# A change to a kernel

A Trainium2 kernel in Tile. Each change is traced through the code before it is run; then its result is given, and at the end why.

## The inputs

From the reference program:

~~~python
D_MODEL = 1024
BATCH = 1
SEQ = 1024
DEPTH = 1
N_MIXERS = 3
RMS_EPS = 1e-6
BLOCK = 128
NEG = -1e30
SWA_HEAD_DIM = 64
SWA_HEADS = D_MODEL // SWA_HEAD_DIM
SWA_KV_HEADS = SWA_HEADS // 8
SWA_GROUP = SWA_HEADS // SWA_KV_HEADS
WINDOW = 128
SB_HEAD_DIM = 64
SB_HEADS = D_MODEL // SB_HEAD_DIM
RET_QK_DIM = 256
RET_HEADS = D_MODEL // RET_QK_DIM
RET_V_DIM = 2 * RET_QK_DIM
D_FF = 4 * D_MODEL
N_A = len(range(0, DEPTH, N_MIXERS))
N_B = len(range(1, DEPTH, N_MIXERS))
N_C = len(range(2, DEPTH, N_MIXERS))
kernel_name = "hybrid_swa_stickbreak_retnet_trunk"
_drawn_inputs = setup_inputs
def setup_inputs(seed: int = 0) -> dict:
    key = jax.random.key(seed)
    ks = jax.random.split(key, 16)
    def dense(k, shape):
        return jax.random.normal(k, shape, jnp.float32) * (shape[-2] ** -0.5)
    def gain(k, shape):
        return 1.0 + 0.02 * jax.random.normal(k, shape, jnp.float32)
    swa_qkv_dim = (SWA_HEADS + 2 * SWA_KV_HEADS) * SWA_HEAD_DIM
    ret_in_dim = 2 * RET_HEADS * RET_QK_DIM + 2 * RET_HEADS * RET_V_DIM
    return {
        "x": jax.random.normal(ks[0], (BATCH, SEQ, D_MODEL), jnp.float32),
        "attn_norm": gain(ks[1], (DEPTH, D_MODEL)),
        "mlp_norm": gain(ks[2], (DEPTH, D_MODEL)),
        "final_norm": gain(ks[3], (D_MODEL,)),
        "swa_w_qkv": dense(ks[4], (N_A, D_MODEL, swa_qkv_dim)),
        "swa_sinks": 0.5 * jax.random.normal(ks[5], (N_A, SWA_HEADS), jnp.float32),
        "swa_w_o": dense(ks[6], (N_A, SWA_HEADS * SWA_HEAD_DIM, D_MODEL)),
        "sb_w_qkv": dense(ks[7], (N_B, D_MODEL, 3 * SB_HEADS * SB_HEAD_DIM)),
        "sb_w_o": dense(ks[8], (N_B, SB_HEADS * SB_HEAD_DIM, D_MODEL)),
        "ret_w_in": dense(ks[9], (N_C, D_MODEL, ret_in_dim)),
        "ret_w_o": dense(ks[10], (N_C, RET_HEADS * RET_V_DIM, D_MODEL)),
        "mlp_w_up": dense(ks[11], (DEPTH, D_MODEL, D_FF)),
        "mlp_w_down": dense(ks[12], (DEPTH, D_FF, D_MODEL)),
    }
def setup_inputs(seed=0):
    import zlib
    import numpy as np
    out = dict(_drawn_inputs(seed))
    spreads = {}
    factors = {'attn_norm': 5.903, 'mlp_norm': 8.462, 'final_norm': 26.979, 'swa_sinks': 82.082}
    for name, (base, spread) in spreads.items():
        noise = np.random.default_rng([zlib.crc32(name.encode()), seed]).standard_normal(out[name].shape)
        drawn = base * np.exp(spread * noise) if base else spread * noise
        out[name] = __import__('jax').numpy.asarray(drawn.astype(out[name].dtype))
    for name, factor in factors.items():
        out[name] = (out[name] * factor).astype(out[name].dtype)
    return out
~~~

## The kernel

This version passes the check below. Parts that the changes do not touch are left out, as marked.

~~~python
import numpy as np
import concourse.bass as bass
import concourse.tile as tile
from concourse import mybir
F32 = mybir.dt.float32
F32R = mybir.dt.float32r
I32 = mybir.dt.int32
AF = mybir.ActivationFunctionType
ALU = mybir.AluOpType
AX = mybir.AxisListType
PSUM = bass.MemoryType.PSUM
P = 128
T = 1024
DM = 1024
KT = DM // P
H = 16
# ... lines 17 to 24 stand in the diff
RATE = 5.05
SCALE = HD ** -0.5
class Ordered:
    def __init__(self, tc, engine):
        self.tc, self.engine, self.ordered, self.prev = tc, engine, False, None
    def __getattr__(self, name):
        method = getattr(self.engine, name)
        def emit(*args, **kw):
            ins = method(*args, **kw)
            if self.ordered and self.prev is not None:
                self.tc.add_manual_dep(
                    ins.ins, self.prev,
                    mybir.DependencyInfo(mybir.DependencyClass.NoSync, mybir.DependencyReason.DATA), reason="order")
            self.prev = ins.ins.name if self.ordered else None
            return ins
        return emit
class Item:
    def __init__(self, first, second):
        self.steps = [first, second] if first else [second]
    def run(self):
        while self.steps:
            self.steps.pop(0)()
def trunk(tc, xT, gains, wqkv, wo, wup, wdn, bias_d, sinks_d, ident_d, mask_d, outT):
    nc = tc.nc
    v, s, g, pe = (Ordered(tc, e) for e in (nc.vector, nc.scalar, nc.gpsimd, nc.tensor))
    const = tc.alloc_tile_pool(name="const", bufs=1)
    big = tc.alloc_tile_pool(name="big", bufs=1)
    pmm = tc.alloc_tile_pool(name="pmm", bufs=2, space=PSUM)
    def atile(dt, name):
        return big.tile([P, 1024], dt, tag="A", name=name, bufs=16)
    def qtile(dt, name):
        return big.tile([P, 1024], dt, tag="Q", name=name, bufs=8)
    def otile(dt, name):
        return big.tile([P, 1024], dt, tag="O", name=name, bufs=6)
    def wtile(dt, name):
        return big.tile([P, 1024], dt, tag="W", name=name, bufs=6)
    def rtile(name):
        return big.tile([P, 1024], F32, tag="R", name=name, bufs=3)
    def mmtile(name):
        return pmm.tile([P, 512], F32, tag="mm", name=name)
    ident = const.tile([P, P], F32, name="ident")
    ones = const.tile([P, P], F32, name="ones")
    mask = const.tile([P, P], I32, name="mask")
    gn = const.tile([P, 3, KT], F32, name="gn")
    sinks = const.tile([P, KT, 4], F32, name="sinks")
    rq = const.tile([P, NB], F32, name="rq")
    eps = const.tile([P, 1], F32, name="eps")
    v.memset(ones, 1.0)
    v.memset(eps, EPS)
    def mm(out, lhsT, rhs, start, stop, **kw):
        pe.matmul(out, lhsT=lhsT, rhs=rhs, start=start, stop=stop, **kw)
    def tr(out, in_):
        pe.transpose(out, in_, ident)
    def wsplit(raw, hi, lo, sl):
        s.copy(hi[:, sl], raw[:, sl])
        v.tensor_tensor(lo[:, sl], raw[:, sl], hi[:, sl].bitcast(F32), op=ALU.subtract)
    def wload(src, alloc, name):
        raw = rtile(f"{name}_r")
        nc.sync.dma_start(raw, src)
        hi = alloc(F32R, f"{name}_h")
        lo = alloc(F32R, f"{name}_l")
        wsplit(raw, hi, lo, slice(0, 1024))
        return hi, lo
    def mm3(ps, w, x, sl, first, last):
        wh, wl = w
        xh, xl = x
        mm(ps, wh, xh[:, sl], first, False)
        mm(ps, wh, xl[:, sl], False, False)
        mm(ps, wl, xh[:, sl], False, last)
    def wsl(w, i):
        return w[0][:, i * P:(i + 1) * P], w[1][:, i * P:(i + 1) * P]
    def colsum(ps, sq, n, first, last):
        for b in range(n):
            mm(ps[:, b:b + 1], sq[:, b * P:(b + 1) * P], ones[:, 0:1], first and b == 0, last and b == n - 1,
               skip_group_check=True)
    def rstd(ps, n, name):
        st = const.tile([P, 4, NB], F32, tag="st", name=f"{name}_st", bufs=3)
        var, y0, b_, y = (st[:, i, 0:n] for i in range(4))
        s.activation(y, ps[:, 0:n], AF.Sqrt, bias=eps, scale=1.0 / DM)
        v.tensor_scalar(var, ps[:, 0:n], 1.0 / DM, EPS, op0=ALU.mult, op1=ALU.add)
        v.reciprocal(y0, y)
        v.tensor_tensor(b_, y0, y0, op=ALU.mult)
        v.scalar_tensor_tensor(b_, b_, -0.5, var, op0=ALU.mult, op1=ALU.mult)
        v.scalar_tensor_tensor(y, b_, 1.5, y0, op0=ALU.add, op1=ALU.mult)
        return y
    def diag(rn, b0, n, dg):
        v.tensor_tensor(dg[:, 0:n * P].rearrange("p (b c) -> p b c", b=n), ident.unsqueeze(1).to_broadcast([P, n, P]),
                        rn[:, b0:b0 + n].unsqueeze(2).to_broadcast([P, n, P]), op=ALU.mult)
    def bcast(n, ps, dg):
        mm(ps[:, 0:n * P], ones, dg[:, 0:n * P], True, True)
    att = tc.alloc_tile_pool(name="att", bufs=1)
    patt = tc.alloc_tile_pool(name="patt", bufs=1, space=PSUM)
    pe.ordered = True
    s.activation(rq, ones[:, 0:NB], AF.Square)
    warm = patt.tile([P, 512], F32, tag="pt", name="warm")
    for i in range(WARM):
        mm(warm[:, 0:P], ones, ones, True, True)
# ... lines 122 to 124 left out
    psk = patt.tile([P, 4, 256], F32, tag="S", name="psk", bufs=2)
    psv = patt.tile([P, 4, 256], F32, tag="S", name="psv", bufs=2)
    psk = psk.rearrange("p a b -> p (a b)")
    psv = psv.rearrange("p a b -> p (a b)")
    ssq, rbc = otile(F32, "ssq"), otile(F32, "rbc")
    HALVES = (slice(0, 512), slice(512, 1024))
    wkv = [(rtile(f"{n}_r"), wtile(F32R, f"{n}_h"), wtile(F32R, f"{n}_l")) for n in ("wk", "wv")]
    def kvpart(i, sl):
        raw, hi, lo = wkv[i]
        nc.sync.dma_start(raw[:, sl], wqkv[8 + i][:, sl])
        wsplit(raw, hi, lo, sl)
    xr = [qtile(F32, f"xr{k}") for k in range(KT)]
    sqs = {0: ssq}
    def squares(k):
        if k:
            sqs[k] = big.tile([P, 1024], F32, tag="PP", name=f"sq{k}", bufs=4)
        s.activation(sqs[k], xr[k], AF.Square)
        if 0 < k < 5:
            g.tensor_tensor(ssq, ssq, sqs[k], op=ALU.add)
        if k > 5:
            v.tensor_tensor(sqs[5], sqs[5], sqs[k], op=ALU.add)
        if k == KT - 1:
            v.tensor_tensor(ssq, ssq, sqs[5], op=ALU.add)
    n1_ps = small("pt", "n1_ps")
    rn = None
    for k in range(KT):
        xh = atile(F32R, f"xh{k}")
        xl = atile(F32R, f"xl{k}")
        for sl in HALVES if k == 0 else (slice(0, 1024),):
            nc.sync.dma_start(xr[k][:, sl], xT[:, k, sl])
            if k == 0 and sl.start == 0:
                nc.sync.dma_start(gn, gains)
                kvpart(0, slice(0, 256))
            s.activation(xh[:, sl], xr[k][:, sl], AF.Copy, scale=gn[:, 0, k:k + 1])
            v.scalar_tensor_tensor(xl[:, sl], xr[k][:, sl], gn[:, 0, k:k + 1], xh[:, sl].bitcast(F32),
                                   op0=ALU.mult, op1=ALU.subtract)
        for ka, sl in ((1, slice(256, 512)), (2, slice(512, 1024))):
            if k == ka:
                kvpart(0, sl)
                kvpart(1, sl)
        if k == 0:
            kvpart(1, slice(0, 256))
# ... lines 167 to 172 left out
        xg.append((xh, xl))
        if k == KT - 1:
            squares(k - 1)
            squares(k)
        for ps, w in ((psk, wkv[0]), (psv, wkv[1])):
            for sl in HALVES:
                mm3(ps[:, sl], wsl(w[1:], k), xg[k], sl, k == 0, k == KT - 1)
            if k == KT - 1 and rn is None:
                colsum(n1_ps, ssq, NB, True, True)
                rn = rstd(n1_ps, NB, "n1")
    qst, o_t, live, wts = {}, {}, {}, {}
# ... lines 184 to 186 left out
    jobs = [("q", m) for m in range(KT)] + [("o", mp) for mp in range(4)]
    def item(queue, first, second):
        it = Item(first, second)
        queue.append(it)
        return it
    def misc(n, any_=True):
        while later:
            it = later.pop(0)
            if it.steps:
                it.steps.pop(0)()
        while n and (evq or (any_ and prq)):
            it = (evq or prq).pop(0)
            if it.steps:
                it.steps.pop(0)()
                later.append(it)
# ... lines 202 to 205 left out
    def prepare(j):
# ... lines 207 to 209 left out
        raw = rtile(f"w{j}_r")
        nc.sync.dma_start(raw, wqkv[m] if kind == "q" else wo[0, m])
        hi, lo = wtile(F32R, f"w{j}_h"), wtile(F32R, f"w{j}_l")
        wts[j] = (hi, lo, [item(
            prq, lambda sl=sl: s.copy(hi[:, sl], raw[:, sl]),
            lambda sl=sl: v.tensor_tensor(lo[:, sl], raw[:, sl], hi[:, sl].bitcast(F32), op=ALU.subtract))
            for sl in HALVES])
    halves_out = []
    def fill_steps():
        for j, (kind, m) in enumerate(jobs):
            if kind == "q":
# ... lines 221 to 223 left out
                a, b = qtile(F32R, f"qa{m}"), qtile(F32R, f"qb{m}")
                qst[m] = (a, b, [])
            else:
                prepare(j + 1)
                if m == 0:
                    for i in range(KT):
                        hm = atile(F32, f"h{i}")
                        nc.sync.dma_start(hm, xT[:, i])
                        h.append(hm)
            hi, lo, its = wts[j]
            flush(its)
            groups = [(m, hf, KT) for hf in range(2)] if kind == "q" else [
                (2 * m + mi, hf, 4) for mi in range(2) for hf in range(2)]
            for mo, hf, nk in groups:
                if len(halves_out) > 1:
                    flush(halves_out.pop(0))
                ps = mmtile(f"f{j}_{mo}_{hf}")
                sl = HALVES[hf]
                for k in range(nk):
                    if kind == "q":
                        w, x = wsl((hi, lo), k), xg[k]
                    else:
                        w, x = wsl((hi, lo), (mo % 2) * 4 + k), o_t[k]
                    mm3(ps, w, x, sl, k == 0, k == nk - 1)
                    if k < nk - 1:
                        yield
                if kind == "q":
                    def hi_part(ps=ps, sl=sl, a=a, b=b):
                        s.copy(a[0:64, sl], ps[0:64])
                        s.copy(b[64:128, sl], ps[64:128])
                    def lo_part(ps=ps, sl=sl, a=a, b=b):
                        v.tensor_tensor(a[64:128, sl], ps[0:64], a[0:64, sl].bitcast(F32), op=ALU.subtract)
                        v.tensor_tensor(b[0:64, sl], ps[64:128], b[64:128, sl].bitcast(F32), op=ALU.subtract)
                    its = [item(evq, hi_part, lo_part)]
                    qst[m][2].append(its)
                else:
                    its = [item(evq, None, lambda ps=ps, sl=sl, mo=mo: v.tensor_tensor(
                        h[mo][:, sl], ps, h[mo][:, sl], op=ALU.add))]
                halves_out.append(its)
                yield
    filler = fill_steps()
    def fill(n):
        for _ in range(n):
            if next(filler, 0) == 0:
                return False
        return True
    def u_sinks(u):
        pr, b = divmod(u, 4)
        if b == 0:
            bias = att.tile([P, 2, P], F32, tag="bias", name=f"bias{pr}", bufs=2)
            nc.sync.dma_start(bias, bias_d[pr])
            live["bias", pr] = bias
        t = att.tile([P, 4, P + 1], F32, tag="t", name=f"t{u}", bufs=4)
        sm = att.tile([P, 3, 4], F32, tag="sm", name=f"sm{u}", bufs=4)
# ... lines 278 to 281 left out
    def u_scores(u):
        pr, b = divmod(u, 4)
        kg = pr // 4
        S = patt.tile([P, 4, 256], F32, tag="S", name=f"S{u}", bufs=2)
# ... lines 286 to 288 left out
        for bl in range(2):
            n = 2 * b + bl
            k0 = max(n - 1, 0) * P
            for hd in range(2):
                q = qst[pr][hd][:, n * P:(n + 1) * P]
                i = 2 * bl + hd
                mm(S[:, i], q, KH[kg][:, k0:k0 + 256], True, False)
                mm(S[:, i], q, KL[kg][:, k0:k0 + 256], False, True)
    def u_take(u):
        b = u % 4
        S, tm = live["S", u], live["t", u][:, :, 0:P]
        if b:
            s.copy(tm, S[:, :, 0:P])
            v.copy_predicated(tm, mask_b, S[:, :, P:2 * P])
        else:
            s.copy(tm[:, 2:4], S[:, 2:4, 0:P])
            v.copy_predicated(tm[:, 0:2], mask_b[:, 0:2], S[:, 0:2, 0:P])
            v.copy_predicated(tm[:, 2:4], mask_b[:, 2:4], S[:, 2:4, P:2 * P])
    def u_bias(u):
        pr, b = divmod(u, 4)
        tm = live["t", u][:, :, 0:P]
        for bl in range(2):
            n = 2 * b + bl
            v.scalar_tensor_tensor(tm[:, 2 * bl:2 * bl + 2], tm[:, 2 * bl:2 * bl + 2], rq[:, n:n + 1],
                                   live["bias", pr], op0=ALU.mult, op1=ALU.add)
    def u_max(u):
        v.tensor_reduce(live["sm", u][:, 0], live["t", u], axis=AX.X, op=ALU.max, negate=True)
# ... lines 316 to 319 left out
    def u_norm(u):
        tm, sm = live["t", u][:, :, 0:P], live["sm", u]
        v.reciprocal(sm[:, 2], sm[:, 1])
        g.tensor_tensor(tm, tm, sm[:, 2].unsqueeze(2).to_broadcast([P, 4, P]), op=ALU.mult)
# ... lines 324 to 329 left out
    def u_split(u):
        pt = live["pt", u]
        hl = att.tile([P, 2, 512], F32R, tag="hl", name=f"hl{u}", bufs=2)
        live["hl", u] = hl
        s.copy(hl[:, 0], pt)
        v.tensor_tensor(hl[:, 1], pt, hl[:, 0].bitcast(F32), op=ALU.subtract)
    def u_masks(u):
        hl = live["hl", u]
        cp = []
        for nm_, co, op_ in (("cur", 1, ALU.is_ge), ("prv", -1, ALU.is_gt)):
            m_ = big.tile([P, 1024], F32R, tag="PP", name=f"{nm_}{u}", bufs=4).rearrange("p (a c) -> p a c", a=2)
            g.affine_select(out=m_.rearrange("p a (h q) -> p (a h) q", h=4),
                            in_=hl.bitcast(F32).rearrange("p a (h q) -> p (a h) q", h=4),
                            pattern=[[0, 8], [co, P]], compare_op=op_, fill=0.0,
                            base=0, channel_multiplier=-co)
            cp.append(m_)
        live["cp", u] = cp
    def u_values(u):
# ... lines 348 to 358 left out
        for i, (bl, n, m_, x) in enumerate(terms):
            mm(pv[:, bl].rearrange("p h q -> p (h q)"), VV[n][:, kg].rearrange("p a d -> p (a d)"),
               m_[:, x, bl * 256:bl * 256 + 256], i == 0, i == len(terms) - 1, skip_group_check=True)
    def u_low(u):
        pv = live["pv", u]
        c = att.tile([P, 256], F32, tag="c", name=f"c{u}", bufs=2).rearrange("p (a q) -> p a q", a=2)
        live["c", u] = c
        s.copy(c[0:64], pv[64:128, :, 0])
        s.copy(c[64:128], pv[0:64, :, 1])
    def u_sum(u):
        pv, c = live["pv", u], live["c", u]
        for hd in range(2):
            rows = slice(hd * 64, hd * 64 + 64)
            v.tensor_tensor(c[rows], pv[rows, :, hd], c[rows], op=ALU.add)
    def u_high(u):
        pr, b = divmod(u, 4)
        if b == 0:
            alloc = otile if pr < 3 else ktile if pr == 3 else wtile if pr == 4 else atile
            o_t[pr] = (alloc(F32R, f"oh{pr}"), alloc(F32R, f"ol{pr}"))
        s.copy(o_t[pr][0][:, b * 256:b * 256 + 256], live["c", u].rearrange("p a q -> p (a q)"))
    def u_rest(u):
        pr, b = divmod(u, 4)
        hi, lo = (x[:, b * 256:b * 256 + 256] for x in o_t[pr])
        v.tensor_tensor(lo, live["c", u].rearrange("p a q -> p (a q)"), hi.bitcast(F32), op=ALU.subtract)
    def ktile(dt, name):
        return big.tile([P, 1024], dt, tag="K", name=name, bufs=4)
# ... lines 385 to 387 left out
    dg1 = [otile(F32, f"dg1_{hf}") for hf in range(2)]
    for hf in range(2):
        diag(rn, hf * 4, 4, dg1[hf])
    v.tensor_scalar(rq, rn, SCALE, None, op0=ALU.mult)
    kf, vT = otile(F32, "kf"), otile(F32, "vT")
    s.copy(vT, psv)
    fill(Q0)
    for hf in range(2):
        ps = small(("pv", "pt")[hf], f"n1_{hf}")
        bcast(4, ps, dg1[hf])
        s.copy(rbc[:, HALVES[hf]], ps)
        v.tensor_tensor(kf[:, HALVES[hf]], psk[:, HALVES[hf]], rbc[:, HALVES[hf]], op=ALU.mult)
    def kprep(kg, queue):
        kh = big.tile([P, 1024], F32R, tag="K", name=f"kh{kg}", bufs=4)
        kl = big.tile([P, 1024], F32R, tag="K", name=f"kl{kg}", bufs=4)
        src = slice(kg * 64, kg * 64 + 64)
        oth = slice(64 - kg * 64, 128 - kg * 64)
        def one(sl):
            s.copy(kh[src, sl], kf[src, sl])
            s.copy(kh[oth, sl], kh[src, sl].bitcast(F32))
        def two(sl):
            v.tensor_tensor(kl[src, sl], kf[src, sl], kh[src, sl].bitcast(F32), op=ALU.subtract)
            v.tensor_copy(kl[oth, sl], kl[src, sl].bitcast(F32))
        KH.append(kh)
        KL.append(kl)
        return [item(queue, lambda sl=sl: one(sl), lambda sl=sl: two(sl)) for sl in HALVES]
    def vprep(n):
        ps = small(("pt", "pv")[n % 2], f"vt{n}")
        tr(ps[:, 0:P], vT[:, n * P:(n + 1) * P])
        vv = att.tile([P, 2, 2, 64], F32R, name=f"vv{n}")
        pv_ = ps[:, 0:P].rearrange("p (g d) -> p g d", g=2)
        s.activation(vv[:, :, 0], pv_, AF.Copy, scale=rn[:, n:n + 1])
        v.scalar_tensor_tensor(vv[:, :, 1], pv_, rn[:, n:n + 1], vv[:, :, 0].bitcast(F32),
                               op0=ALU.mult, op1=ALU.subtract)
        VV.append(vv)
    flush(kprep(0, []))
    fill(8 - Q0)
    for n in range(NB):
        fill(1)
        misc(1)
        vprep(n)
    NU = 4 * KT
    for u in range(3):
        u_sinks(u)
    kprep(1, prq)
    for e in (v, s, g):
        e.ordered = True
    due = 0.0
    for i in range(-2, NU + 2):
        n3 = [0, 0, 0]
        for x in range(3):
            due += RATE / 3
            n3[x] = int(due)
            due -= n3[x]
        on = lambda u: 0 <= u < NU
        if on(i + 2):
            u_scores(i + 2)
        if on(i - 2):
            u_sum(i - 2)
        if on(i + 1):
            u_exp(i + 1, (0, 1))
        misc(1, False)
        fill(n3[0])
        if on(i + 2):
            u_take(i + 2)
        if on(i - 2):
            u_high(i - 2)
        if on(i + 1):
            u_exp(i + 1, (2, 3))
        if on(i):
            u_transpose(i)
        if on(i - 2):
            u_rest(i - 2)
        if on(i + 2):
            u_bias(i + 2)
        if on(i + 1):
            u_norm(i + 1)
        if on(i):
            u_split(i)
            u_masks(i)
        if on(i + 2):
            u_max(i + 2)
        misc(1)
        fill(n3[1])
        misc(1 + (len(prq) > 2))
        if on(i - 1):
            u_values(i - 1)
            u_low(i - 1)
        misc(1, False)
        fill(n3[2])
        if on(i + 3) and i + 3 > 2:
            u_sinks(i + 3)
    while fill(1):
        misc(1)
# ... lines 482 to 644 stand in the diff
    const.release()
def kernel(**inputs):
    import concourse.bacc as _bacc
    from concourse.bass_utils import run_bass_kernel_spmd as _run
    a = {n: np.asarray(x) for n, x in inputs.items()}
    x = a["x"].reshape(T, DM)
    arrays = {
        "xT": x.T.reshape(KT, P, T).transpose(1, 0, 2),
# ... lines 653 to 660 stand in the diff
    dist = idx[:, None] - idx[None, :]
    dist = np.where(dist >= 0, dist, dist + P).astype(np.float32)
    slopes = np.exp2(np.float32(-8.0) * np.arange(1, H + 1, dtype=np.float32) / np.float32(H))
    bias = -slopes[:, None, None] * dist
    arrays["bias"] = bias.reshape(KT, 2, P, P).transpose(0, 2, 1, 3)
    arrays["ident"] = np.eye(P, dtype=np.float32)
    arrays["mask"] = (idx[None, :] <= idx[:, None]).astype(np.int32)
    arrays = {n: np.ascontiguousarray(x) for n, x in arrays.items()}
    nc = _bacc.Bacc("TRN2", target_bir_lowering=False, num_devices=1, dynamic_dma_scratch_size=1024)
    d = {n: nc.dram_tensor(n, x.shape, mybir.dt.from_np(x.dtype), kind="ExternalInput").ap() for n, x in arrays.items()}
    out = nc.dram_tensor("outT", (P, KT, T), F32, kind="ExternalOutput").ap()
    with tile.TileContext(nc) as tc:
        trunk(tc, d["xT"], d["gains"], d["wqkv"], d["wo"], d["wup"], d["wdn"], d["bias"], d["sinks"],
              d["ident"], d["mask"], out)
    r = _run(nc, [arrays], core_ids=[0])
    return np.ascontiguousarray(r.results[0]["outT"].transpose(2, 1, 0).reshape(1, T, DM))
~~~

## The check

Each version is built for the chip and then run in the instruction-level simulator with its race detector on. The run must end, and the outputs must be finite and agree with the reference within bounds. A version can fail by a data race, a semaphore race, a deadlock, NaN or inf, wrong values, a read of memory that it has not written, or a refusal by the build. The simulator fills memory that was never written with NaN and refuses most reads of bytes that still belong to an earlier tile. Tile gives a tile its slot at its first write; tiles of one tag take their slots in the order in which the code first writes them, while other ready work may be reordered; a deadlock over slots is found when the kernel is built.

## Change 1, to the kernel above

~~~diff
--- before.py
+++ after.py
@@ -17,8 +17,7 @@
 HD = 64
 NB = T // P
 DFF = 4096
-NCH = 8
-FJ = 4
+NG = DFF // (2 * P)
 EPS = 1e-6
 WARM = 9
 Q0 = 4
@@ -482,163 +481,353 @@
     misc(100)
     for e in (v, s, g):
         e.ordered = False
-    def oproj1(done):
-        ws = [wload(wo[1, 0], wtile, "wo1_0")]
-        oo = [o_t[4 + kk] for kk in range(4)]
-        for mp in range(4):
-            w = ws[mp]
-            if mp < 3:
-                ws.append(wload(wo[1, mp + 1], wtile, f"wo1_{mp + 1}"))
-            for m in (2 * mp, 2 * mp + 1):
-                ps = [mmtile(f"o1_{m}_{hf}") for hf in range(2)]
-                for hf in range(2):
-                    for kk in range(4):
-                        mm3(ps[hf], wsl(w, (m % 2) * 4 + kk), oo[kk], HALVES[hf], kk == 0, kk == 3)
-                    v.tensor_tensor(h[m][:, HALVES[hf]], ps[hf], h[m][:, HALVES[hf]], op=ALU.add)
-                done(m)
     patt.release()
     att.release()
     mlp = tc.alloc_tile_pool(name="mlp", bufs=1)
-    pml = tc.alloc_tile_pool(name="pml", bufs=6, space=PSUM)
-    cnt = [0]
-    def bank(name):
-        cnt[0] += 1
-        if cnt[0] % 4 == 0:
+    dram = tc.alloc_tile_pool(name="dram", bufs=1, space=bass.MemoryType.DRAM)
+    pml = tc.alloc_tile_pool(name="pml", bufs=1, space=PSUM)
+    BANKS = {"X": 3, "Z": 1, "Y": 2}
+    def bank(tag, name):
+        if tag == "mm":
             return mmtile(name)
-        return pml.tile([P, 512], F32, tag="mm", name=name)
-    def dtile(dt, name):
-        return mlp.tile([P, 1024], dt, tag="W", name=name, bufs=4)
-    def xtile(dt, name):
-        return mlp.tile([P, 1024], dt, tag="X", name=name, bufs=2)
-    u = []
-    ssq2 = xtile(F32, "ssq2")
-    def norm2(m):
-        alloc = qtile if m < 4 else otile if m < 7 else atile
-        uh, ul = alloc(F32R, f"uh{m}"), alloc(F32R, f"ul{m}")
-        u.append((uh, ul))
-        s.activation(uh, h[m], AF.Copy, scale=gn[:, 1, m:m + 1])
-        v.scalar_tensor_tensor(ul, h[m], gn[:, 1, m:m + 1], uh.bitcast(F32), op0=ALU.mult, op1=ALU.subtract)
-        if m == 0:
-            s.activation(ssq2, h[m], AF.Square)
+        return pml.tile([P, 512], F32, tag=tag, name=name, bufs=BANKS[tag])
+    def pptile(dt, name):
+        return big.tile([P, 1024], dt, tag="PP", name=name, bufs=4)
+    def two(tile_):
+        return tile_.rearrange("p (a c) -> p a c", a=2)
+    def temp(name):
+        return mlp.tile([P, 2, 512], F32, tag="t4", name=name, bufs=6)
+    def sqtile(name):
+        return mlp.tile([P, 512], F32, tag="sq", name=name, bufs=4)
+    def split1(src, alloc, name):
+        t = two(alloc(F32R, name))
+        s.copy(t[:, 0], src)
+        v.tensor_tensor(t[:, 1], src, t[:, 0].bitcast(F32), op=ALU.subtract)
+        return t[:, 0], t[:, 1]
+    def split2(src, alloc, name):
+        hi, lo = two(alloc(F32R, f"{name}_h")), two(alloc(F32R, f"{name}_l"))
+        s.copy(hi, src)
+        v.tensor_tensor(lo, src, hi.bitcast(F32), op=ALU.subtract)
+        return [(hi[:, i], lo[:, i]) for i in range(2)]
+    def mm3b(ps, w, x, c, first, last):
+        (wh, wl), (xh, xl) = w, x
+        c = slice(c * P, c * P + P)
+        mm(ps, wh[:, c], xh, first, False, skip_group_check=True)
+        mm(ps, wh[:, c], xl, False, False, skip_group_check=True)
+        mm(ps, wl[:, c], xh, False, last, skip_group_check=True)
+    hd = dram.tile([KT, P, T], F32, name="hd")
+    hid = dram.tile([7, NG // 2, P, 2, 512], F32, name="hid")
+    stat = {}
+    def stat_sum(hf):
+        ps = bank("Y", f"n2s{hf}")
+        parts = stat.pop(("sq", hf))
+        for i, sq in enumerate(parts):
+            colsum(ps, sq, 4, i == 0, i == len(parts) - 1)
+        rn2 = rstd(ps, 4, f"n2_{hf}")
+        dg = sqtile(f"dg2_{hf}")
+        diag(rn2, 0, 4, dg)
+        stat["dg", hf] = dg
+    def stat_bcast(hf):
+        ps = bank("Y", f"n2b{hf}")
+        bcast(4, ps, stat.pop(("dg", hf)))
+        return ps
+    def square(m, hf):
+        sl = HALVES[hf]
+        sq = sqtile(f"sq2_{m}_{hf}")
+        s.activation(sq, h[m][:, sl], AF.Square)
+        parts = stat.setdefault(("sq", hf), [])
+        if m in (0, 6, 7):
+            parts.append(sq)
         else:
-            sq = xtile(F32, f"sq2_{m}")
-            s.activation(sq, h[m], AF.Square)
-            (g if m < 5 else v).tensor_tensor(ssq2, ssq2, sq, op=ALU.add)
-    oproj1(norm2)
-    rbc2 = mlp.tile([P, 1024], F32, name="rbc2")
-    n2 = {}
-    def colsum2():
-        ps = bank("n2_ps")
-        colsum(ps, ssq2, NB, True, True)
-        rn2 = rstd(ps, NB, "n2")
-        n2["dg"] = [xtile(F32, f"dg2_{hf}") for hf in range(2)]
-        for hf in range(2):
-            diag(rn2, hf * 4, 4, n2["dg"][hf])
-    def bcast2():
-        for hf in range(2):
-            ps = bank(f"n2_{hf}")
-            bcast(4, ps, n2["dg"][hf])
-            s.copy(rbc2[:, HALVES[hf]], ps)
-    def up_evac(ps2, hh, hl):
-        for hf in range(2):
-            sl = HALVES[hf]
-            a = mlp.tile([P, 512], F32, tag="a", name=f"a{cnt[0]}_{hf}", bufs=2)
-            v.scalar_tensor_tensor(a, ps2[hf], 0.0, rbc2[:, sl], op0=ALU.max, op1=ALU.mult)
-            v.tensor_tensor(a, a, a, op=ALU.mult)
-            s.copy(hh[:, sl], a)
-            v.tensor_tensor(hl[:, sl], a, hh[:, sl].bitcast(F32), op=ALU.subtract)
-    for c in range(NCH):
-        last = c == NCH - 1
-        hid = []
-        for j in range(FJ):
-            f = c * FJ + j
-            w = wload(wup[f], wtile, f"wu{f}")
-            if c % 2 == 0:
-                hh = big.tile([P, 1024], F32R, tag="K", name=f"hh{f}", bufs=4)
-                hl = big.tile([P, 1024], F32R, tag="PP", name=f"hl{f}", bufs=4)
+            (g if m < 5 else v).tensor_tensor(parts[0], parts[0], sq, op=ALU.add)
+    x1, XP = [], {}
+    def norm_first(rb):
+        for i in range(4):
+            xt = temp(f"x1_{i}")
+            for e in range(2):
+                m = 2 * i + e
+                v.scalar_tensor_tensor(xt[:, e], h[m][:, HALVES[0]], gn[:, 1, m:m + 1], rb, op0=ALU.mult, op1=ALU.mult)
+            x1.append(xt)
+            XP["b11", i], XP["b21", i] = split2(xt, qtile, f"xb{i}")
+    def norm_second(rb):
+        xtile = [lambda dt, n: atile(dt, n)] * 16 + [lambda dt, n: ktile(dt, n)] * 4
+        def alloc(dt, name):
+            return xtile.pop(0)(dt, name)
+        tt = {}
+        for i in range(4):
+            xt, ta = temp(f"x2_{i}"), temp(f"ta{i}")
+            for e in range(2):
+                m = 2 * i + e
+                v.scalar_tensor_tensor(xt[:, e], h[m][:, HALVES[1]], gn[:, 1, m:m + 1], rb, op0=ALU.mult, op1=ALU.mult)
+                nc.sync.dma_start(hd[m], h[m])
+            v.tensor_tensor(ta[:, 1], xt[:, 0], x1[i][:, 0], op=ALU.subtract)
+            v.tensor_tensor(ta[:, 0], xt[:, 1], ta[:, 1], op=ALU.subtract)
+            XP["t2", i], XP["t1", i] = split2(ta, alloc, f"xt{i}")
+            XP["b22", i] = split1(xt[:, 1], alloc, f"xc{i}")
+            g.tensor_tensor(x1[i][:, 0], ta[:, 0], x1[i][:, 0], op=ALU.subtract)
+            g.tensor_tensor(x1[i][:, 1], x1[i][:, 1], ta[:, 0], op=ALU.subtract)
+            tt[i] = x1[i]
+            XP["t3", i], XP["t4", i] = split2(tt[i], alloc, f"xu{i}")
+    def ring():
+        tags, n = [wtile] * 6 + [otile] * 6, [0]
+        def alloc(dt, name):
+            n[0] += 1
+            return tags[(n[0] - 1) % 12](dt, name)
+        return alloc
+    walloc = ring()
+    WU = {}
+    def up_first(p, alloc):
+        raw = two(rtile(f"wu{p}a"))
+        nc.sync.dma_start(raw, wup[p, 0])
+        WU["a11", p], WU["a12", p] = split2(raw, alloc, f"wa{p}")
+        return raw
+    def up_rest(p, raw=None):
+        if raw is None:
+            raw = two(rtile(f"wu{p}c"))
+            nc.sync.dma_start(raw, wup[p, 0])
+        rw = two(rtile(f"wu{p}b"))
+        nc.sync.dma_start(rw, wup[p, 1])
+        sa, sb = temp(f"sa{p}"), temp(f"sb{p}")
+        g.tensor_tensor(sb[:, 0], raw[:, 0], rw[:, 0], op=ALU.subtract)
+        g.tensor_tensor(sa[:, 0], rw[:, 1], sb[:, 0], op=ALU.subtract)
+        g.tensor_tensor(sa[:, 1], rw[:, 0], rw[:, 1], op=ALU.add)
+        WU["s2", p], WU["s1", p] = split2(sa, walloc, f"ws{p}")
+        g.tensor_tensor(sb[:, 1], raw[:, 1], sa[:, 0], op=ALU.subtract)
+        WU["a22", p] = split1(rw[:, 1], walloc, f"wb{p}")
+        WU["s3", p], WU["s4", p] = split2(sb, walloc, f"wt{p}")
+    PS, SN, OUT = {}, {}, {}
+    TERM = {1: ("a11", "b11"), 2: ("a12", "b21"), 3: ("s4", "b22"), 4: ("a22", "t4"),
+            5: ("s1", "t1"), 6: ("s2", "t2"), 7: ("s3", "t3")}
+    def relu2(out, a):
+        v.scalar_tensor_tensor(out, a, 0.0, a, op0=ALU.max, op1=ALU.mult)
+    def up_product(n, p):
+        wn, xn = TERM[n]
+        key = {1: "X", 6: "X", 7: "X", 4: "X", 2: "Z", 5: "Y", 3: "Y"}[n]
+        first, last = n in (1, 2, 5), n in (4, 2, 3)
+        if first:
+            PS[key, p] = bank(key, f"u{key}{p}")
+        ps = PS[key, p]
+        for i in range(4):
+            mm3b(ps, WU[wn, p], XP[xn, i], i, first and i == 0, last and i == 3)
+        if n == 1:
+            SN[p] = temp(f"sna{p}"), temp(f"snb{p}")
+            OUT[p] = two(pptile(F32, f"oa{p}")), two(pptile(F32, f"ob{p}")), two(pptile(F32, f"oc{p}"))
+        (sna, snb), (oa, ob, oc) = SN[p], OUT[p]
+        c11, c22, c21, c12 = oa[:, 0], oa[:, 1], snb[:, 1], sna[:, 1]
+        def store(i, ap):
+            nc.sync.dma_start(hid[i - 1, p // 2][:, p % 2], ap)
+        if n == 1:
+            s.copy(sna[:, 0], ps)
+        elif n == 2:
+            v.tensor_tensor(sna[:, 0], ps, sna[:, 0], op=ALU.add)
+            relu2(c11, sna[:, 0])
+            store(2, c11)
+        elif n == 6:
+            s.copy(sna[:, 1], ps)
+        elif n == 7:
+            s.copy(snb[:, 0], ps)
+            v.tensor_tensor(snb[:, 0], PS["Y", p], snb[:, 0], op=ALU.add)
+            relu2(c22, snb[:, 0])
+            store(5, c22)
+            v.tensor_tensor(ob[:, 0], c11, c22, op=ALU.add)
+            store(1, ob[:, 0])
+        elif n == 4:
+            s.activation(snb[:, 1], ps, AF.Relu)
+            v.tensor_tensor(c21, snb[:, 1], snb[:, 1], op=ALU.mult)
+            v.tensor_tensor(ob[:, 1], c21, c11, op=ALU.subtract)
+            store(4, ob[:, 1])
+            g.tensor_tensor(c21, c21, c22, op=ALU.add)
+            store(7, c21)
+        elif n == 3:
+            v.tensor_tensor(c12, ps, c12, op=ALU.add)
+            relu2(c12, c12)
+            v.tensor_tensor(oc[:, 0], c11, c12, op=ALU.add)
+            store(6, oc[:, 0])
+            g.tensor_tensor(oc[:, 1], c12, c22, op=ALU.subtract)
+            store(3, oc[:, 1])
+    early = [lambda dt, n: otile(dt, n)] * 6
+    def ealloc(dt, name):
+        return early.pop(0)(dt, name)
+    woa = [wtile] * 4 + [pptile] * 4
+    def wo_load(mp):
+        return wload(wo[1, mp], lambda dt, n: woa.pop(0)(dt, n), f"wo1_{mp}")
+    ws = [wo_load(mp) for mp in range(4)]
+    for p in range(3):
+        up_first(p, ealloc)
+    rb = None
+    for hf in range(2):
+        for m in range(KT):
+            ps = mmtile(f"o1_{m}_{hf}")
+            for kk in range(4):
+                mm3(ps, wsl(ws[m // 2], (m % 2) * 4 + kk), o_t[4 + kk], HALVES[hf], kk == 0, kk == 3)
+            v.tensor_tensor(h[m][:, HALVES[hf]], ps, h[m][:, HALVES[hf]], op=ALU.add)
+            square(m, hf)
+            if hf == 1 and m == 1:
+                stat_sum(0)
+            if hf == 1 and m == 3:
+                norm_first(stat_bcast(0))
+    up_product(1, 0)
+    stat_sum(1)
+    up_product(2, 0)
+    up_product(1, 1)
+    rb = stat_bcast(1)
+    norm_second(rb)
+    up_rest(0)
+    up_product(2, 1)
+    up_product(1, 2)
+    up_product(2, 2)
+    order = [(6, 0), (5, 0), (7, 0), (6, 1), (4, 0), (3, 0), (5, 1), (7, 1), (6, 2), (4, 1), (3, 1), (5, 2), (7, 2)]
+    for p in range(2, NG):
+        nxt = p + 1
+        if p > 2:
+            order += [(6, p), (5, p), (7, p)]
+        order += ([(1, nxt)] if nxt < NG else []) + [(4, p)] + ([(2, nxt)] if nxt < NG else []) + [(3, p)]
+    up_rest(1)
+    for n, p in order:
+        if n == 6 and p == 1:
+            up_rest(2)
+        if (n == 6 and p > 1) or (n == 5 and p == 1 and False):
+            if p + 1 < NG:
+                up_rest(p + 1, up_first(p + 1, walloc))
+        up_product(n, p)
+    A11, A12, A21, A22 = range(4)
+    DOWN = {1: (A11, A22, ALU.add), 4: (A22, None, None), 5: (A11, A12, ALU.add), 7: (A12, A22, ALU.subtract),
+            2: (A21, A22, ALU.add), 3: (A11, None, None), 6: (A21, A11, ALU.subtract)}
+    INTO = {1: ((0, 0, 1), (1, 1, 1)), 4: ((0, 0, 1), (1, 0, 1)), 5: ((0, 0, -1), (0, 1, 1)), 7: ((0, 0, 1),),
+            2: ((1, 0, 1), (1, 1, -1)), 3: ((0, 1, 1), (1, 1, 1)), 6: ((1, 1, 1),)}
+    SEQ = (1, 4, 5, 7, 2, 3, 6)
+    h = []
+    for m in range(KT):
+        hm = atile(F32, f"hr{m}")
+        nc.sync.dma_start(hm, hd[m])
+        h.append(hm)
+    def operands(n, gg, alloc):
+        a, b, op = DOWN[n]
+        xr_ = two(ktile(F32, f"hr{n}_{gg}"))
+        nc.sync.dma_start(xr_, hid[n - 1, gg])
+        wr = two(rtile(f"wd{n}_{gg}"))
+        nc.sync.dma_start(wr, wdn[a, gg])
+        if op is not None:
+            w2 = two(pptile(F32, f"we{n}_{gg}"))
+            nc.sync.dma_start(w2, wdn[b, gg])
+            wr_, wr = wr, temp(f"wf{n}_{gg}")
+            g.tensor_tensor(wr[:, 0], wr_[:, 0], w2[:, 0], op=op)
+            g.tensor_tensor(wr[:, 1], wr_[:, 1], w2[:, 1], op=op)
+        return split2(wr, alloc, f"dw{n}_{gg}"), split2(xr_, alloc, f"dx{n}_{gg}")
+    qalloc = [lambda dt, n: qtile(dt, n)] * 8
+    fin = {}
+    def sumsq(key, parts, hf, cols, eng):
+        for m in parts:
+            if key not in fin:
+                fin[key] = sqtile(f"ssq3{key}")[:, 0:cols.stop - cols.start]
+                s.activation(fin[key], h[m][:, cols], AF.Square)
             else:
-                alloc = atile if j < 3 else xtile
-                hh, hl = alloc(F32R, f"hh{f}"), alloc(F32R, f"hl{f}")
-            ps2 = [bank(f"u{f}_{hf}") for hf in range(2)]
-            order = [(0, 0, 8), (1, 0, 8)] if f else [(0, 0, 7), (1, 0, 7), (0, 7, 8), (1, 7, 8)]
-            for i, (hf, ka, kb) in enumerate(order):
-                for k in range(ka, kb):
-                    mm3(ps2[hf], wsl(w, k), u[k], HALVES[hf], k == 0, k == KT - 1)
-                if f == 1 and i == 0:
-                    bcast2()
-            if f == 0:
-                colsum2()
-                held = (ps2, hh, hl)
-            elif f == 1:
-                up_evac(*held)
-                up_evac(ps2, hh, hl)
-                pe.ordered = False
+                sq = sqtile(f"sq3_{key}_{m}")[:, 0:cols.stop - cols.start]
+                s.activation(sq, h[m][:, cols], AF.Square)
+                eng.tensor_tensor(fin[key], fin[key], sq, op=ALU.add)
+    def finish(t0, t1, sums, tags):
+        sl, n = slice(t0, t1), t1 - t0
+        nb = n // P
+        ps_s = bank(tags[0], f"n3_{t0}")
+        for i, sq in enumerate(sums):
+            colsum(ps_s, sq, nb, i == 0, i == len(sums) - 1)
+        rn3 = rstd(ps_s, nb, f"n3_{t0}")
+        yield
+        dg = sqtile(f"dg{t0}")
+        end = t1 == T
+        out = [temp(f"out{t0}_{i}") for i in range(4)]
+        oms = [out[m // 2][:, m % 2, 0:n] for m in range(KT)]
+        for m in range(KT):
+            s.activation(oms[m], h[m][:, sl], AF.Copy, scale=gn[:, 2, m:m + 1])
+        diag(rn3, 0, nb, dg)
+        ps = bank(tags[1], f"n3b_{t0}")
+        bcast(nb, ps, dg)
+        if end:
+            rb3 = ps[:, 0:n]
+        else:
+            rb3 = sqtile(f"rb{t0}")[:, 0:n]
+            s.copy(rb3, ps[:, 0:n])
+        yield
+        for m in range(KT):
+            (v if end else g).tensor_tensor(oms[m], oms[m], rb3, op=ALU.mult)
+            if m % 2:
+                nc.sync.dma_start(outT[:, m - 1:m + 1, sl], out[m // 2][:, :, 0:n])
+    def evac(n, ps4, c0, c1):
+        for mp, ps in enumerate(ps4):
+            for mb, hf, sign in INTO[n]:
+                m = 2 * mp + mb
+                dst = h[m][:, hf * 512 + c0:hf * 512 + c1]
+                if sign > 0:
+                    v.tensor_tensor(dst, ps, dst, op=ALU.add)
+                else:
+                    v.tensor_tensor(dst, dst, ps, op=ALU.subtract)
+    def step(ps4, w, x, g_, order_):
+        for mp in order_:
+            mm3b(ps4[mp], w, x, mp, g_ == 0, g_ == NG - 1)
+    for k, n in enumerate(SEQ[:-1]):
+        tags = ("X", "X", "X", "Z") if k % 2 == 0 else ("Y", "Y", "mm", "mm")
+        ps4 = [bank(t, f"d{n}_{mp}") for mp, t in enumerate(tags)]
+        for gg in range(NG // 2):
+            wv_, xv_ = operands(n, gg, walloc)
+            for e in range(2):
+                step(ps4, wv_[e], xv_[e], 2 * gg + e, range(4))
+        evac(n, ps4, 0, 512)
+    sumsq("a", range(KT), 0, HALVES[0], g)
+    sumsq("b", range(0, KT, 2), 1, HALVES[1], g)
+    n = SEQ[-1]
+    keep = []
+    last_tags = [wtile] * 6 + [otile] * 6 + [qtile] * 8 + [atile] * 8 + [ktile] * 4
+    banks = [bank("X", f"d{n}_{i}") for i in range(3)] + [bank("Z", f"d{n}_3")]
+    ps_q = [[banks[2 * q + mp // 2][:, (mp % 2) * 256:(mp % 2) * 256 + 256] for mp in range(4)] for q in range(2)]
+    def lalloc(dt, name):
+        return last_tags.pop(0)(dt, name)
+    todo = [finish(0, 512, [fin["a"]], ("Y", "Y"))]
+    def mmq(q, e_w, e_x, g_, mp):
+        (wh, wl), (xh, xl) = e_w, e_x
+        c, tq = slice(mp * P, mp * P + P), slice(q * 256, q * 256 + 256)
+        first, last = g_ == 0 and mp % 2 == 0, g_ == NG - 1
+        ps = ps_q[q][mp]
+        mm(ps, wh[:, c], xh[:, tq], first, False, skip_group_check=True)
+        mm(ps, wh[:, c], xl[:, tq], False, False, skip_group_check=True)
+        mm(ps, wl[:, c], xh[:, tq], False, last, skip_group_check=True)
+    for gg in range(NG // 2):
+        wv_, xv_ = operands(n, gg, lalloc)
+        for e in range(2):
+            keep.append((wv_[e], xv_[e]))
+            for mp in range(4):
+                mmq(0, wv_[e], xv_[e], 2 * gg + e, mp)
+        if gg in (2, 4, 6):
+            next(todo[0], None)
+    q0 = slice(512, 768)
+    evac(n, ps_q[0], 0, 256)
+    sumsq("c", (1, 3, 5, 7), 1, q0, v)
+    todo = [finish(512, 768, [fin["b"][:, 0:256], fin["c"]], ("Y", "Y"))]
+    sq7 = []
+    for mp in (0, 1, 2, 3):
+        for g_ in range(NG):
+            w_, x_ = keep[g_]
+            if mp % 2 == 0:
+                mmq(1, w_, x_, g_, mp)
             else:
-                up_evac(ps2, hh, hl)
-            hid.append((hh, hl))
-        if not last:
-            for mp in range(4):
-                w = wload(wdn[c, mp], dtile, f"wd{c}_{mp}")
-                for mi in range(2):
-                    m = 2 * mp + mi
-                    for hf in range(2):
-                        sl = slice(hf * 512, hf * 512 + 512)
-                        ps = bank(f"d{c}_{m}_{hf}")
-                        for j in range(FJ):
-                            mm3(ps, wsl(w, mi * 4 + j), hid[j], sl, j == 0, j == FJ - 1)
-                        v.tensor_tensor(h[m][:, sl], ps, h[m][:, sl], op=ALU.add)
+                (wh, wl), (xh, xl) = w_, x_
+                c, tq = slice(mp * P, mp * P + P), slice(256, 512)
+                ps = ps_q[1][mp]
+                mm(ps, wh[:, c], xh[:, tq], False, False, skip_group_check=True)
+                mm(ps, wh[:, c], xl[:, tq], False, False, skip_group_check=True)
+                mm(ps, wl[:, c], xh[:, tq], False, g_ == NG - 1, skip_group_check=True)
+        if mp < 3:
+            next(todo[0], None)
+        dst = h[2 * mp + 1][:, 768:1024]
+        v.tensor_tensor(dst, ps_q[1][mp], dst, op=ALU.add)
+        if mp < 3:
+            sumsq("d", (2 * mp + 1,), 1, slice(768, 1024), v)
         else:
-            pe.ordered = True
-            ws = [wload(wdn[c, mp], dtile if mp < 2 else wtile, f"wd{c}_{mp}") for mp in range(4)]
-            todo = []
-            def finish(t0, t1, ps_s, sq):
-                sl, n = slice(t0, t1), t1 - t0
-                nb = n // P
-                colsum(ps_s, sq, nb, False, True)
-                rn3 = rstd(ps_s, nb, f"n3_{t0}")
-                yield
-                dg = otile(F32, f"dg{t0}")
-                ps = bank(f"n3b_{t0}")
-                tag, bufs = {0: ("Q", 8), 512: ("PP", 4), 768: ("A", 16)}[t0]
-                out = [big.tile([P, 2, 512], F32, tag=tag, name=f"out{t0}_{i}", bufs=bufs) for i in range(4)]
-                oms = [out[m // 2][:, m % 2, 0:n] for m in range(KT)]
-                end = t1 == T
-                for m in range(KT):
-                    s.activation(oms[m], h[m][:, sl], AF.Copy, scale=gn[:, 2, m:m + 1])
-                diag(rn3, 0, nb, dg)
-                bcast(nb, ps, dg)
-                rb3 = ps[:, 0:n] if end else dg[:, 512:512 + n]
-                if not end:
-                    s.copy(rb3, ps[:, 0:n])
-                yield
-                for m in range(KT):
-                    (v if end else g).tensor_tensor(oms[m], oms[m], rb3, op=ALU.mult)
-                    if m % 2:
-                        nc.sync.dma_start(outT[:, m - 1:m + 1, sl], out[m // 2][:, :, 0:n])
-            for t0, t1 in ((0, 512), (512, 768), (768, 1024)):
-                sl = slice(t0, t1)
-                n = t1 - t0
-                ssq3 = big.tile([P, 512], F32, tag="K", name=f"ssq{t0}", bufs=4)[:, 0:n]
-                ps_s = bank(f"n3_{t0}")
-                for m in range(KT):
-                    ps = bank(f"d{c}_{m}_{t0}")
-                    for j in range(FJ):
-                        mm3(ps[:, 0:n], wsl(ws[m // 2], (m % 2) * 4 + j), hid[j], sl, j == 0, j == FJ - 1)
-                    v.tensor_tensor(h[m][:, sl], ps[:, 0:n], h[m][:, sl], op=ALU.add)
-                    if m == 0:
-                        s.activation(ssq3, h[m][:, sl], AF.Square)
-                    else:
-                        sq = big.tile([P, 512], F32, tag="K", name=f"sq3_{m}_{t0}", bufs=4)[:, 0:n]
-                        s.activation(sq, h[m][:, sl], AF.Square)
-                        if m < KT - 1:
-                            v.tensor_tensor(ssq3, ssq3, sq, op=ALU.add)
-                    if m in (1, 4, 6) and todo:
-                        next(todo[0], None)
-                todo = [finish(t0, t1, ps_s, sq)]
-                colsum(ps_s, ssq3, n // P, True, False)
-            for _ in todo[0]:
-                pass
+            sq = sqtile("sq3_last")[:, 0:256]
+            s.activation(sq, dst, AF.Square)
+    for _ in finish(768, 1024, [fin["b"][:, 256:512], fin["d"], sq], ("mm", "mm")):
+        pass
     pml.release()
+    dram.release()
     mlp.release()
     pmm.release()
     big.release()
@@ -653,8 +842,9 @@
         "gains": np.stack([a["attn_norm"][0], a["mlp_norm"][0], a["final_norm"]]).reshape(3, KT, P).transpose(2, 0, 1),
         "wqkv": a["swa_w_qkv"][0].reshape(KT, P, 10, P).transpose(2, 1, 0, 3).reshape(10, P, 1024),
         "wo": a["swa_w_o"][0].reshape(2, 4, P, 4, 2, P).transpose(0, 3, 2, 4, 1, 5).reshape(2, 4, P, 1024),
-        "wup": a["mlp_w_up"][0].reshape(KT, P, DFF // P, P).transpose(2, 1, 0, 3).reshape(DFF // P, P, 1024),
-        "wdn": a["mlp_w_down"][0].reshape(NCH, FJ, P, 4, 2, P).transpose(0, 3, 2, 4, 1, 5).reshape(NCH, 4, P, 1024),
+        "wup": a["mlp_w_up"][0].reshape(4, 2, P, NG, 2, P).transpose(3, 4, 2, 1, 0, 5).reshape(NG, 2, P, 2, 512),
+        "wdn": a["mlp_w_down"][0].reshape(NG // 2, 2, 2, P, 4, 2, P).transpose(5, 2, 0, 3, 1, 4, 6).reshape(
+            4, NG // 2, P, 2, 512),
         "sinks": np.broadcast_to(a["swa_sinks"][0].reshape(1, KT, 1, 2), (P, KT, 2, 2)).reshape(P, KT, 4),
     }
     idx = np.arange(P)
~~~

### Trace

**Step 1. The diff, hunk by hunk.**
- Constants: `NCH`, `FJ` go; `NG` = 4096/256 = 16.
- `oproj1`, `norm2`, `colsum2`, `up_evac` and the chunk loop are removed.
- Pools: `mlp` has tag `t4` (6 bufs, 4 KiB) and `sq` (4 bufs, 2 KiB). `pml` has tags X 3, Z 1, Y 2. A DRAM pool holds `hd` and `hid`.
- Helpers `split1`, `split2`, `mm3b`, and `square`/`stat_sum`/`stat_bcast` on `sq` and Y.
- `norm_first`, `norm_second`: tags t4, Q, A, K. `up_first`, `up_rest`: R, t4, W, O.
- `up_product`: seven products per p, on X, Z, Y, t4, PP, storing to `hid`.
- Down part: `operands`, `evac`, `finish`, seven products, output by token ranges.
- Host: new layouts of `wup` and `wdn`.

**Step 2. Space.** Pool `big` holds A 16, Q 8, O 6, W 6, R 3, K 4, PP 4 = 47 tiles × 4096 = 192512 bytes. `mlp` is 6 × 4096 + 4 × 2048 = 32768. The removed `mlp` was W 4 × 4096, X 2 × 4096, `rbc2` 4096, `a` 2 × 2048 = 32768, exactly equal. The printed const tiles are ident, ones and mask 1536, gn 96, sinks 128, rq 32, eps at most 32, st 384: 2208. Sum 227488, against 229376 − 1024 = 228352 with the kernel's scratch size. `const`'s tiles are untouched by the diff, so the total equals the old one. PSUM: pmm 2 + 3 + 1 + 2 = 8 banks, the number the Trainium skill's PSUM page gives.

**Step 3. Up algebra.** `wup[p, r]` holds `[P, e, i*128+c]`, so `raw` = A11, A12 and `rw` = A21, A22. `sb0` = A11−A21 (s3), `sa0` = A22−sb0 (s2), `sa1` = A21+A22 (s1), `sb1` = A12−s2 (s4). On the other side `ta1` = B12−B11, `ta0` = B22−ta1, `x1[:,0]` becomes ta0−B11 = B22−B12, and `x1[:,1]` becomes B21−ta0, the negative of the usual T4, which suits adding product 4 into X. X runs P1, +P6, +P7, +P4'. The Winograd form closes.

**Step 4. Down algebra.** `hid` rows: c11+c22, c11, c12−c22, c21−c11, c22, c11+c12, c21+c22. With `DOWN` and `INTO` these are Strassen's seven products: C11 = M1+M4−M5+M7, C12 = M3+M5, C21 = M2+M4, C22 = M1−M2+M3+M6. `wdn` index a = 2·mb + r follows from transpose(5,2,0,3,1,4,6). Consistent.

**Step 5. Slots before the MLP.** `ws` takes W, W, W, W, PP, PP, PP, PP. `oh4`, `ol4` already hold two W slots, so W is 6 of 6 and PP 4 of 4; the three `up_first` calls take all six O. Each older tile there has had its last reader written already.

**Step 6. Tag `sq`.** Does square(1,1) block? For hf 0, parts m = 0, 6, 7 stay live (3), and hf 1 m = 0 makes 4. `sq2_1_1` comes on top of these four, as the fifth. Its slot comes from `colsum(ps, sq, 4, ...)` in `stat_sum(0)`, written later in the code. That PE work follows only the o-projection matmuls, none of which reads `sq2_1_1`. It can therefore issue and free three slots.

**Step 7. Tag A in `norm_second`.** Five tiles per i. Live at entry: eight h, since the six `oh5..ol7` have finished. By the end of i = 2 fifteen are wanted; 8 + 6 = 14 are free until h6 and h7 go. Their last readers, `v.scalar_tensor_tensor(xt[:, e], ...)` and `nc.sync.dma_start(hd[m], h[m])` for i = 3, do not read the fifteenth tile, and v is unordered there. Tag A by itself can move.

**Step 8. Tag `t4`, in order of first write.** Allocation is `bufs=6`.
- `norm_first(stat_bcast(0))`, at hf = 1, m = 3, writes x1_0, x1_1, x1_2, x1_3: slots 1 to 4.
- `up_product(1, 0)`: `SN[p] = temp(f"sna{p}"), temp(f"snb{p}")`, then `s.copy(sna[:, 0], ps)`: sna0 takes slot 5. snb0 is unwritten until n = 7, so it takes none.
- `up_product(2, 0)` rewrites sna0; no new slot.
- `up_product(1, 1)`: `s.copy(sna[:, 0], ps)` for sna1 takes slot 6.
- `norm_second(rb)`: x2_0's first write is `v.scalar_tensor_tensor(xt[:, e], h[m][:, HALVES[1]], ...)`. It is the seventh tile.

**Step 9. Can one of the six be released before x2_0 is written?**
x1_0 is read by `v.tensor_tensor(ta[:, 1], xt[:, 0], x1[i][:, 0], op=ALU.subtract)`, which itself reads x2_0; it is then rewritten by g and read by `split2(tt[i], ...)`. So x1_0 waits on x2_0. x1_1 to x1_3 are read the same way in trips 1 to 3, needing x2_1, x2_2, x2_3, whose first writes come after x2_0 in the tag order.
sna0 is used until product 3: `c12 = sna[:, 1]`, written at n = 6 and read at n = 3. Product 6 reads `XP["t2", i]`, made by `split2(ta, ...)` from ta0..ta3, hence from x2_0. sna1 is held likewise until (3, 1).
All six holders depend on the write that needs a slot. Reordering cannot help: the cycle consists of data dependences plus the fixed first-write order.

**Step 10. Could fewer be held?** Even with sna1 absent, x2_0 would take slot 6 and ta0 would be the seventh. ta0 is written before any x1_0 release, and x2_0 is still wanted for `v.tensor_tensor(ta[:, 0], xt[:, 1], ...)`. The cycle does not hang on one miscounted tile.

**Step 11. Remaining places.** In the down phase `hd` and `hid` are DRAM tiles read after being stored. `finish(768, 1024, [..., sq])` receives the square of h[7], and "d" covers 1, 3, 5; the sums are complete. Nothing there comes earlier than step 8.

**Step 12. Weighing.** The algebra, layouts, banks and bytes hold. The `t4` cycle is certain on every schedule and arises at build time, before any value is computed. The forecast is a deadlock over the slots of `t4`, reported when the kernel is built, at the first write of x2_0.

Verdict before the run: it deadlocks (chance of passing: 4 in 100).

### Result

The version deadlocked.

~~~text
DeadlockException: Deadlock detected!
Tile wu1b_3471 (needed by I-3472, InstDMACopy from kernel.py::589) is waiting for a slot of tag 'R' of pool 'big' (bufs=3); all of that tag's slots are held by wu0b_3399, wu0c_3397, wu1c_3469.
Tile x2_0_3313 (needed by I-3315, InstTensorScalarPtr from kernel.py::32) is waiting for a slot of tag 't4' of pool 'mlp' (bufs=6); all of that tag's slots are held by sna0_3248, sna1_3305, x1_0_3141, x1_1_3148, x1_2_3155, x1_3_3162.
If the tiles on a line above must be live at the same time, raise bufs= for their tag or give some of them another tag.
  line 862, in kernel: with tile.TileContext(nc) as tc:
~~~

## Trying a fix

Steps 8 and 9 found it: `x2_0` is the seventh tile of `t4` (`bufs=6`), and all six holders wait on it; the `R` line for `wu1b` only follows. A repair can give `x2` and `ta` other slots; `R` is idle there. `last_tags` repeats the slip in `K`.

~~~diff
--- before.py
+++ after.py
@@ -556,5 +556,5 @@
         tt = {}
         for i in range(4):
-            xt, ta = temp(f"x2_{i}"), temp(f"ta{i}")
+            xt, ta = two(rtile(f"x2_{i}")), two(rtile(f"ta{i}"))
             for e in range(2):
                 m = 2 * i + e
@@ -777,5 +777,5 @@
     n = SEQ[-1]
     keep = []
-    last_tags = [wtile] * 6 + [otile] * 6 + [qtile] * 8 + [atile] * 8 + [ktile] * 4
+    last_tags = [wtile] * 6 + [otile] * 6 + [qtile] * 8 + [atile] * 8 + [ktile] * 3 + [pptile]
     banks = [bank("X", f"d{n}_{i}") for i in range(3)] + [bank("Z", f"d{n}_3")]
     ps_q = [[banks[2 * q + mp // 2][:, (mp % 2) * 256:(mp % 2) * 256 + 256] for mp in range(4)] for q in range(2)]
~~~

`t4` then holds four `x1` and two `sna`; each `x1` frees without needing another `t4` slot. In `R`, each `x2` and `ta` frees before its slot is needed, so `wu0c` follows. In the last product four kept `K` tiles plus `hr6_7` made five for four slots; the last now takes `PP`, where only `we6_7` is transient. No bytes are added. Mid-group PSUM reads and rounding against the bounds remain untested. Chance of passing: 80 in 100.

The patched version passed the check.

The pass confirms that the build finishes and the values agree, though not on a chip. Both lines cure a cycle; the `K` line was not run alone. Given up: `wu0c` now queues in `R` behind `x2` and `ta`, so its load waits until one of them is released. "only `we6_7` is transient" is too narrow: `we6_0` to `we6_6` pass through `PP` too. By the same count, giving that trip's `xr_` a `PP` slot would also do; that was not run.

## Why change 1 failed

Two rules apply, both from the build's slot order, the first to the reported cycle in `t4` and the second to the unreported one in `K`: a first write past `bufs` needs a holder that can finish without it, and kept tiles that share a tag with the raw tile they are split from must leave a slot for it. Before the change `up_evac` had its scratch in tag `a`, `norm2` had tag `X` for its squares, and the last chunk's kept tiles shared no tag with the raw tiles, which were in `R`.

On a chip. The build stops while the instructions are being ordered, so no program exists and nothing reaches a chip.

The trace in hindsight. Steps 8 and 9 decided it: they named the tag, the waiting tile and its six holders before the run.

Step 11 passed over a second cycle, which no message showed. At gg = 7 the final product's `lalloc` gives `ktile` to all four split tiles, after `hr6_7` took a `K` slot. The fifth is the low half of `dx6_7`: its write reads `hr6_7`, and the two `dw6_7` tiles and the high half are kept.

To carry over. For each tag, list the first writes in code order and, at each write past `bufs`, check whether some holder can finish without that write and without the first writes that wait behind it; include scratch tiles that are shared between interleaved parts and tiles that are kept late.
